# A change to a kernel

A Trainium2 kernel in Tile. Each change is traced through the code before it is run; then its result is given, and at the end why.

## The inputs

From the reference program:

~~~python
D_MODEL = 2048
BATCH = 1
SEQ = 1024
DEPTH = 1
CHUNK = 64
EPS = 1e-6
D_A = D_MODEL // 2
A_HEADS = 8
A_DK = D_A // A_HEADS
A_DV = D_A // A_HEADS
D_B = D_MODEL // 2
CONV_W = 3
N_BRANCH = 2
IN_SIZES = (D_A, D_A, D_A, D_A, D_B, D_B, D_B, D_B)
IN_COLS = sum(IN_SIZES)
kernel_name = "hgrn2_shortconv_gated_hybrid"
_drawn_inputs = setup_inputs
def setup_inputs(seed: int = 0) -> dict:
    key = jax.random.key(seed)
    ks = jax.random.split(key, 16)
    f32 = jnp.float32
    nrm = lambda k, shape, scale: (jax.random.normal(k, shape, f32) * scale)
    return {
        "x": nrm(ks[0], (BATCH, SEQ, D_MODEL), 1.0),
        "c": nrm(ks[1], (BATCH, D_MODEL), 1.0),
        "w_ada": nrm(ks[2], (DEPTH, D_MODEL, 3 * D_MODEL), D_MODEL ** -0.5),
        "b_ada": nrm(ks[3], (DEPTH, 3 * D_MODEL), 0.02),
        "g_pre": 1.0 + nrm(ks[4], (DEPTH, D_MODEL), 0.02),
        "w_in": nrm(ks[5], (DEPTH, D_MODEL, IN_COLS), D_MODEL ** -0.5),
        "lb_logits": nrm(ks[6], (DEPTH + 1, D_A), 0.1),
        "g_head_a": 1.0 + nrm(ks[7], (DEPTH, A_DV), 0.02),
        "conv_w": nrm(ks[8], (DEPTH, CONV_W, D_B), CONV_W ** -0.5),
        "conv_b": nrm(ks[9], (DEPTH, D_B), 0.02),
        "w_up_a": nrm(ks[10], (DEPTH, D_A, D_MODEL), D_A ** -0.5),
        "w_up_b": nrm(ks[11], (DEPTH, D_B, D_MODEL), D_B ** -0.5),
        "w_merge": nrm(ks[12], (DEPTH, D_MODEL, N_BRANCH * D_MODEL), D_MODEL ** -0.5),
        "b_merge": nrm(ks[13], (DEPTH, N_BRANCH * D_MODEL), 0.02),
        "w_o": nrm(ks[14], (DEPTH, D_MODEL, D_MODEL), D_MODEL ** -0.5),
        "g_post": 1.0 + nrm(ks[15], (DEPTH, D_MODEL), 0.02),
    }
def setup_inputs(seed=0):
    import zlib
    import numpy as np
    out = dict(_drawn_inputs(seed))
    spreads = {}
    factors = {'g_pre': 3.018,
     'lb_logits': 3.998,
     'g_head_a': 64.0,
     'conv_b': 37.842,
     'b_merge': 8.0,
     'g_post': 14.766}
    for name, (base, spread) in spreads.items():
        noise = np.random.default_rng([zlib.crc32(name.encode()), seed]).standard_normal(out[name].shape)
        drawn = base * np.exp(spread * noise) if base else spread * noise
        out[name] = __import__('jax').numpy.asarray(drawn.astype(out[name].dtype))
    for name, factor in factors.items():
        out[name] = (out[name] * factor).astype(out[name].dtype)
    return out
~~~

## The kernel

This version passes the check below.

~~~python
from contextlib import ExitStack
import concourse.bass as bass
import concourse.tile as tile
from concourse import mybir
from concourse.masks import make_identity
from concourse._compat import with_exitstack
F32 = mybir.dt.float32
F32R = mybir.dt.float32r
U8 = mybir.dt.uint8
AF = mybir.ActivationFunctionType
ALU = mybir.AluOpType
AX = mybir.AxisListType
P = 128
S = 1024
D = 2048
KT = D // P
HS = 512
NH = 8
CH = 64
EPS = 1e-6
@with_exitstack
def tile_hgrn2_shortconv_block(
    ctx: ExitStack,
    tc: tile.TileContext,
    x, c, w_ada, b_ada, g_pre, w_in, lb_logits, g_head_a, conv_w, conv_b,
    w_up_a, w_up_b, w_merge, b_merge, w_o, g_post, out,
):
    nc = tc.nc
    mult, add, sub = ALU.mult, ALU.add, ALU.subtract
    x = x[0]
    out = out[0]
    w_ada_v = w_ada[0].rearrange("(k p) (t e) -> p k t e", p=P, t=3)
    halves_v = lambda w: w[0].rearrange("(g two p) e -> p two g e", p=P, two=2)
    w_in_v, w_merge_v = halves_v(w_in), halves_v(w_merge)
    w_up_a_v, w_up_b_v = halves_v(w_up_a), halves_v(w_up_b)
    w_o_v = w_o[0].rearrange("(g two p) (q c e) -> p two g q c e", p=P, two=2, q=2, c=2)
    const = ctx.enter_context(tc.tile_pool(name="const", bufs=1))
    wp = ctx.enter_context(tc.tile_pool(name="wp", bufs=2))
    big = ctx.enter_context(tc.tile_pool(name="big", bufs=38, side="right"))
    dram = ctx.enter_context(tc.tile_pool(name="dram", bufs=1, space=bass.MemoryType.DRAM))
    psum = ctx.enter_context(tc.tile_pool(name="psum", bufs=4, space=bass.MemoryType.PSUM))
    NU = 48
    u_scr = [dram.tile([P, 3, HS], F32, name=f"u_scr{i}") for i in range(NU)]
    s_scr = [dram.tile([P, 2, S], F32, name=f"s_scr{i}") for i in range(NU)]
    hb_scr = [[dram.tile([P, S], F32, name=f"hb_scr{p}_{g}") for g in range(8)] for p in range(3)]
    y_scr = [dram.tile([P, S], F32, name=f"y_scr{i}") for i in range(16)]
    g_scr = [dram.tile([P, S], F32, name=f"g_scr{i}") for i in range(32)]
    pb_scr = [dram.tile([P, S], F32, name=f"pb_scr{i}") for i in range(16)]
    m_scr = [dram.tile([P, S], F32, name=f"m_scr{i}") for i in range(16)]
    t_scr = [[dram.tile([P, S], F32, name=f"t{n}_scr{i}") for i in range(8)] for n in range(4)]
    gg_scr = dram.tile([P, D], F32, name="gg_scr")
    def ps(tag, name):
        return psum.tile([P, HS], F32, tag=tag, name=name)
    def bigt(dt, name):
        return big.tile([P, S], dt, tag="big", name=name)
    def pair(name):
        return big.tile([P, 2, HS], F32R, tag="big", name=name)
    const.tile([P, 32], F32, name="pad")
    ident = const.tile([P, P], F32, name="ident")
    make_identity(nc, ident)
    rows_c = const.tile([16, P], F32, name="rows_c")
    nc.scalar.dma_start(out=rows_c, in_=c[0].rearrange("(n p) -> n p", p=P))
    rows_a = const.tile([80, P], F32, name="rows_a")
    rows_b = const.tile([49, P], F32, name="rows_b")
    b_rows = b_ada[0].rearrange("(n p) -> n p", p=P)
    nc.gpsimd.dma_start(out=rows_a[0:16], in_=g_pre[0].rearrange("(n p) -> n p", p=P))
    nc.gpsimd.dma_start(out=rows_a[16:48], in_=b_rows[0:32])
    nc.gpsimd.dma_start(out=rows_a[48:80], in_=b_merge[0].rearrange("(n p) -> n p", p=P))
    nc.gpsimd.dma_start(out=rows_b[0:24], in_=conv_w[0].rearrange("j (n p) -> (j n) p", p=P))
    nc.gpsimd.dma_start(out=rows_b[24:32], in_=conv_b[0].rearrange("(n p) -> n p", p=P))
    nc.gpsimd.dma_start(out=rows_b[32:48], in_=lb_logits.rearrange("r (n p) -> (r n) p", p=P))
    nc.gpsimd.dma_start(out=rows_b[48:49], in_=g_head_a)
    eps_t = const.tile([P, 1], F32, name="eps_t")
    nc.vector.memset(eps_t, EPS)
    ones = const.tile([P, P], F32, name="ones")
    nc.vector.memset(ones, 1.0)
    pc = ps("aux", "pc")
    nc.tensor.transpose(out=pc[:, 0:16], in_=rows_c, identity=ident[0:16, 0:16])
    c_act = const.tile([P, 16], F32, name="c_act")
    nc.scalar.activation(out=c_act, in_=pc[:, 0:16], func=AF.Exp, scale=-1.0)
    nc.vector.tensor_scalar(out=c_act, in0=c_act, scalar1=1.0, scalar2=None, op0=add)
    nc.vector.reciprocal(out=c_act, in_=c_act)
    nc.vector.tensor_mul(out=c_act, in0=pc[:, 0:16], in1=c_act)
    cols = const.tile([P, 80 + 49], F32, name="cols")
    nc.tensor.transpose(out=pc[:, 16:96], in_=rows_a, identity=ident[0:80, 0:80])
    nc.tensor.transpose(out=pc[:, 96:145], in_=rows_b, identity=ident[0:49, 0:49])
    nc.vector.tensor_copy(out=cols, in_=pc[:, 16:145])
    gpre_c = cols[:, 0:16]
    bshift_c = cols[:, 16:32]
    bscale_c = cols[:, 32:48]
    bm_c = cols[:, 48:80]
    cw_c = cols[:, 80:104]
    cb_c = cols[:, 104:112]
    gh_c = cols[:, 128:129]
    ones_r = const.tile([P, P], F32R, name="ones_r")
    nc.vector.tensor_copy(out=ones_r, in_=ones)
    ss = const.tile([P, 8, 2], F32, name="ss")
    rr = const.tile([P, 8], F32, name="rr")
    lo_h, hi_h = slice(0, HS), slice(HS, S)
    halves = [lo_h, hi_h]
    def mm3(o, ah, al, bh, bl, first, last, pin=False):
        mm = nc.tensor.matmul(o, ah, bh, start=first, stop=False, skip_group_check=True)
        if pin:
            tc.keep_in_program_order(mm)
        nc.tensor.matmul(o, ah, bl, start=False, stop=False, skip_group_check=True)
        nc.tensor.matmul(o, al, bh, start=False, stop=last, skip_group_check=True)
    def split_w(raw, shape=(8, P), out_t=None):
        if out_t is None:
            out_t = [wp.tile([P, *shape], F32R, tag=t, name=t) for t in ("w_hi", "w_lo")]
        hi, lo = out_t
        nc.scalar.copy(out=hi, in_=raw)
        nc.vector.tensor_sub(out=lo, in0=raw, in1=hi.bitcast(F32))
        return hi, lo
    def split_h(t, raw, eng):
        eng(out=t[:, 0], in_=raw)
        nc.vector.tensor_sub(out=t[:, 1], in0=raw, in1=t[:, 0].bitcast(F32))
    STAGES = ("p1", "p6", "p2", "p7", "p5", "p4", "p3")
    def factor(stage, he, ho, tmp):
        b11, b12, b21, b22 = he[:, lo_h], he[:, hi_h], ho[:, lo_h], ho[:, hi_h]
        v = nc.vector
        if stage == "p1":
            return b11
        if stage == "p6":
            v.tensor_sub(out=b11, in0=b12, in1=b11)
            t = tmp()
            v.tensor_sub(out=t, in0=b22, in1=b11)
            v.tensor_sub(out=b12, in0=b22, in1=b12)
            return t
        if stage == "p2":
            return b21
        if stage == "p7":
            return b12
        if stage == "p5":
            return b11
        if stage == "p4":
            t = tmp()
            v.tensor_sub(out=t, in0=b22, in1=b11)
            v.tensor_sub(out=b21, in0=t, in1=b21)
            return b21
        return b22
    def product(o, w, f, more=False, pin=False, gs=None):
        n = len(f)
        for g in gs or range(n):
            mm3(o, w[0][:, g], w[1][:, g], f[g][:, 0], f[g][:, 1], g == 0 and not more, g == n - 1, pin)
    ph_pool = tc.tile_pool(name="ph0", bufs=2)
    ph = ph_pool.__enter__()
    xrow = [[None] * 2 for _ in range(8)]
    xT = [None] * KT
    def load_x(si):
        for q in range(2):
            t = bigt(F32, f"x_{si}_{q}")
            nc.sync.dma_start(out=t, in_=x[si * P:(si + 1) * P, q * S:(q + 1) * S])
            xrow[si][q] = t
    def norm_x(si):
        for q in range(2):
            xq = xrow[si][q]
            junk = wp.tile([P, S], F32, tag="raw", name="junk", bufs=5)
            if q:
                nc.scalar.activation(out=junk, in_=xq, func=AF.Square, accum_out=ss[:, si, q:q + 1])
            else:
                nc.vector.scalar_tensor_tensor(out=junk, in0=xq, scalar=1.0, in1=xq, op0=mult, op1=mult, accum_out=ss[:, si, q:q + 1])
        rs = rr[:, si:si + 1]
        nc.vector.tensor_add(out=rs, in0=ss[:, si, 0:1], in1=ss[:, si, 1:2])
        nc.scalar.activation(out=rs, in_=rs, func=AF.Sqrt, scale=1.0 / D, bias=eps_t)
        nc.vector.reciprocal(out=rs, in_=rs)
        if si % 2:
            nc.vector.tensor_scalar(out=xrow[si][1], in0=xrow[si][1], scalar1=rs, scalar2=None, op0=mult)
        else:
            nc.scalar.activation(out=xrow[si][1], in_=xrow[si][1], func=AF.Copy, scale=rs)
        nc.gpsimd.tensor_scalar(out=xrow[si][0], in0=xrow[si][0], scalar1=rs, scalar2=0.0, op0=mult, op1=add)
    def transpose_x(hf):
        for k in range(KT):
            p = ps("mm", "px")
            for st in range(4):
                nc.tensor.transpose(out=p[:, st * P:(st + 1) * P],
                                    in_=xrow[hf * 4 + st][k // 8][:, (k % 8) * P:(k % 8 + 1) * P], identity=ident)
            if hf == 0:
                xT[k] = bigt(F32, f"xT_{k}")
            if k % 2:
                nc.vector.tensor_copy(out=xT[k][:, halves[hf]], in_=p)
            else:
                nc.scalar.copy(out=xT[k][:, halves[hf]], in_=p)
    a_c = const.tile([P, 16], F32, name="a_c")
    sh_c = const.tile([P, 16], F32, name="sh_c")
    n_ada = [0]
    def ada_load(t, q, k):
        n_ada[0] += 1
        if n_ada[0] % 3:
            raw = bigt(F32, "ada_raw").rearrange("p (k e) -> p k e", k=2)
        else:
            raw = ph.tile([P, 2, HS], F32, tag="ada", name="ada_raw", bufs=4)
        nc.sync.dma_start(out=raw, in_=w_ada_v[:, k:k + 2, t, q * HS:(q + 1) * HS])
        return raw
    def ada_pair(q):
        prow = ps("aux", "prow")
        row_p, row_v = (ph.tile([P, HS], F32, tag=t, name=t) for t in ("row_p", "row_v"))
        for k in range(0, KT, 2):
            sr, hr = ada_load(1, q, k), ada_load(0, q, k)
            for j in (k, k + 1):
                sc = c_act[:, j:j + 1]
                nc.tensor.matmul(prow[0:1, :], sc, sr[:, j - k, :], start=(j == 0), stop=(j == KT - 1))
                if j == 0:
                    nc.vector.tensor_scalar(out=row_v, in0=hr[:, 0, :], scalar1=sc, scalar2=None, op0=mult)
                else:
                    nc.vector.scalar_tensor_tensor(out=row_v, in0=hr[:, j - k, :], scalar=sc, in1=row_v, op0=mult, op1=add)
        nc.scalar.copy(out=row_p[0:1, :], in_=prow[0:1, :])
        pa = ps("aux", "pa")
        for n_p, row, c0 in ((1, row_p, 0), (P, row_v, 4)):
            for b in range(4):
                nc.tensor.matmul(pa[:, c0 + b:c0 + b + 1], row[0:n_p, b * P:(b + 1) * P], ones[0:n_p, 0:1],
                                 start=(b == 0 and c0 == 0), stop=(b == 3), skip_group_check=True)
        k4 = slice(4 * q, 4 * q + 4)
        nc.vector.tensor_add(out=a_c[:, k4], in0=pa[:, 0:4], in1=bscale_c[:, k4])
        nc.vector.scalar_tensor_tensor(out=a_c[:, k4], in0=a_c[:, k4], scalar=1.0, in1=gpre_c[:, k4], op0=add, op1=mult)
        nc.vector.tensor_add(out=sh_c[:, k4], in0=pa[:, 4:8], in1=bshift_c[:, k4])
    fa = {s: [None] * 8 for s in STAGES}
    keep = [None] * 4
    def factors_a(gs, vec=()):
        parts = []
        for g in gs:
            ke, ko = 2 * g, 2 * g + 1
            he, ho = xT[ke], xT[ko]
            if g % 2 == 0:
                keep[g // 2] = big.tile([P, 2, HS], F32, tag="big", name=f"keep{g // 2}")
            b11, b12, b21, b22 = he[:, lo_h], he[:, hi_h], ho[:, lo_h], keep[g // 2][:, g % 2]
            for o, i, k in ((he, he, ke), (b22, ho[:, hi_h], ko), (b21, b21, ko)):
                if g in vec:
                    nc.vector.tensor_scalar(out=o, in0=i, scalar1=a_c[:, k:k + 1], scalar2=sh_c[:, k:k + 1], op0=mult, op1=add)
                else:
                    nc.scalar.activation(out=o, in_=i, func=AF.Identity, scale=a_c[:, k:k + 1], bias=sh_c[:, k:k + 1])
            parts.append((g, b11, b12, b21, b22))
        def keep_f(s, g, raw):
            fa[s][g] = pair(f"f{s}_{g}")
            split_h(fa[s][g], raw, nc.scalar.copy)
        for g, b11, b12, b21, b22 in parts:
            keep_f("p1", g, b11)
        for g, b11, b12, b21, b22 in parts:
            nc.vector.tensor_sub(out=b12, in0=b22, in1=b12)
            nc.vector.tensor_add(out=b11, in0=b12, in1=b11)
            keep_f("p6", g, b11)
        for g, b11, b12, b21, b22 in parts:
            keep_f("p2", g, b21)
        for g, b11, b12, b21, b22 in parts:
            keep_f("p7", g, b12)
    def factors_b(g):
        xx = big.tile([P, 2, HS], F32, tag="big", name="xx")
        t2, b21 = fa["p6"][g].bitcast(F32), fa["p2"][g].bitcast(F32)
        b22 = keep[g // 2][:, g % 2]
        v = nc.vector
        v.tensor_add(out=xx[:, 0], in0=t2[:, 0], in1=t2[:, 1])
        v.tensor_add(out=xx[:, 1], in0=b21[:, 0], in1=b21[:, 1])
        v.tensor_sub(out=xx[:, 1], in0=xx[:, 0], in1=xx[:, 1])
        v.tensor_sub(out=xx[:, 0], in0=b22, in1=xx[:, 0])
        for n, raw in enumerate((xx[:, 0], xx[:, 1], b22)):
            t = pair(f"fb{n}_{g}")
            split_h(t, raw, nc.scalar.copy)
            nc.gpsimd.dma_start(out=hb_scr[n][g], in_=t.rearrange("p a b -> p (a b)").bitcast(F32))
    for si in range(8):
        load_x(si)
    for si in range(4):
        norm_x(si)
    transpose_x(0)
    for si in range(4, 8):
        norm_x(si)
    transpose_x(1)
    ada_pair(0)
    for q in range(1, 4):
        ada_pair(q)
        factors_a((2 * q - 2, 2 * q - 1))
    factors_a((6, 7), vec=(7,))
    ph_pool.__exit__(None, None, None)
    ph_pool = tc.tile_pool(name="ph1", bufs=1, reuse_waits="tile")
    ph = ph_pool.__enter__()
    units = [(w_in_v, (2 * j) * 1024 + i * P, (2 * j + 1) * 1024 + i * P) for i in range(NH) for j in range(4)]
    units += [(w_merge_v, 256 * m, 256 * m + P) for m in range(16)]
    def load_q(view, par, e0):
        raw = wp.tile([P, 8, P], F32, tag="raw", name="w_raw", bufs=5)
        nc.sync.dma_start(out=raw, in_=view[:, par, :, e0:e0 + P])
        return raw
    def unit_a(u):
        view, e1, e2 = units[u]
        a11, a21 = load_q(view, 0, e1), load_q(view, 0, e2)
        a22, a12 = load_q(view, 1, e2), load_q(view, 1, e1)
        o = ph.tile([P, 3, HS], F32, tag="o", name="o", bufs=2)
        s1, s2, s4 = (ph.tile([P, 8, P], F32, tag=f"s{n}", name=f"s{n}") for n in (1, 2, 4))
        px, py = ps("mm", "px"), ps("mm", "py")
        w1 = split_w(a11)
        if u:
            product(px, w1, fa["p1"])
        nc.vector.tensor_add(out=s1, in0=a21, in1=a22)
        nc.vector.tensor_sub(out=s2, in0=s1, in1=a11)
        nc.gpsimd.dma_start(out=s_scr[u][:, 0], in_=s1.rearrange("p a b -> p (a b)"))
        w6 = split_w(s2)
        if u == 0:
            for gs in (range(6), (6, 7)):
                product(px, w1, fa["p1"], pin=True, gs=gs)
                product(py, w6, fa["p6"], pin=True, gs=gs)
        nc.scalar.copy(out=o[:, 2], in_=px)
        if u:
            product(py, w6, fa["p6"])
        nc.vector.tensor_add(out=o[:, 1], in0=o[:, 2], in1=py)
        nc.vector.tensor_sub(out=s4, in0=a12, in1=s2)
        nc.gpsimd.dma_start(out=s_scr[u][:, 1], in_=s4.rearrange("p a b -> p (a b)"))
        product(px, split_w(a12), fa["p2"], more=True)
        nc.scalar.copy(out=o[:, 0], in_=px)
        nc.vector.tensor_sub(out=a21, in0=a11, in1=a21)
        product(py, split_w(a21), fa["p7"], more=True)
        nc.vector.tensor_add(out=o[:, 2], in0=o[:, 2], in1=py)
        nc.gpsimd.dma_start(out=u_scr[u], in_=o)
    gacc = [None]
    def gate_step(n):
        eb, kq = n // 8, n % 8
        raw = bigt(F32, "ga_raw").rearrange("p (k e) -> p k e", k=2)
        nc.sync.dma_start(out=raw, in_=w_ada_v[:, 2 * kq:2 * kq + 2, 2, eb * HS:(eb + 1) * HS])
        if kq == 0:
            gacc[0] = bigt(F32, "gacc")
        acc = gacc[0][:, lo_h]
        for j in range(2):
            k = 2 * kq + j
            if k == 0:
                nc.vector.tensor_scalar(out=acc, in0=raw[:, 0, :], scalar1=c_act[:, 0:1], scalar2=None, op0=mult)
            else:
                nc.vector.scalar_tensor_tensor(out=acc, in0=raw[:, j, :], scalar=c_act[:, k:k + 1], in1=acc, op0=mult, op1=add)
        if kq == 7:
            pg = ps("aux", "pg")
            nc.tensor.matmul(pg, ones, acc, start=True, stop=True)
            bg = bigt(F32, "bg")
            e0 = eb * HS
            nc.gpsimd.dma_start(out=bg[:, lo_h], in_=b_ada[:, 2 * D + e0:2 * D + e0 + HS].to_broadcast([P, HS]))
            nc.gpsimd.dma_start(out=bg[:, hi_h], in_=g_post[:, e0:e0 + HS].to_broadcast([P, HS]))
            gg = gacc[0][:, hi_h]
            nc.vector.tensor_add(out=gg, in0=pg, in1=bg[:, lo_h])
            nc.vector.tensor_mul(out=gg, in0=gg, in1=bg[:, hi_h])
            nc.gpsimd.dma_start(out=gg_scr[:, e0:e0 + HS], in_=gg)
    def sums_o(g):
        b11, b12, b21, b22 = (bigt(F32, "wo").rearrange("p (a b) -> p a b", a=2) for _ in range(4))
        for t, par, c in ((b12, 0, 1), (b22, 1, 1), (b11, 0, 0), (b21, 1, 0)):
            nc.sync.dma_start(out=t, in_=w_o_v[:, par, g, :, c, :])
        v = nc.vector
        v.tensor_sub(out=b22, in0=b22, in1=b12)
        v.tensor_sub(out=b12, in0=b12, in1=b11)
        v.tensor_add(out=b11, in0=b22, in1=b11)
        v.tensor_sub(out=b21, in0=b11, in1=b21)
        for n, t in enumerate((b12, b11, b22, b21)):
            nc.gpsimd.dma_start(out=t_scr[n][g], in_=t.rearrange("p a b -> p (a b)"))
    for u in range(NU):
        unit_a(u)
        if u < 16:
            if u % 2 == 0:
                factors_b(u // 2)
        elif u < 32:
            gate_step(2 * u - 32)
            gate_step(2 * u - 31)
        elif u % 2 == 0:
            sums_o((u - 32) // 2)
    ph_pool.__exit__(None, None, None)
    ph_pool = tc.tile_pool(name="ph2", bufs=1, reuse_waits="tile")
    ph = ph_pool.__enter__()
    fb = {s: [None] * 8 for s in ("p5", "p4", "p3")}
    for n, s in enumerate(("p5", "p4", "p3")):
        for g in range(8):
            fb[s][g] = pair(f"f{s}_{g}")
            nc.gpsimd.dma_start(out=fb[s][g].rearrange("p a b -> p (a b)").bitcast(F32), in_=hb_scr[n][g])
    third = (ph.tile([P, 8, P], F32R, name="hi3"), big.tile([P, 8, P], F32R, tag="big", name="lo3"))
    n_b = [0]
    def split_b(raw):
        n_b[0] += 1
        return split_w(raw, out_t=third if n_b[0] % 3 == 0 else None)
    def load_b(u):
        view, e1, e2 = units[u]
        s1, s4 = (wp.tile([P, 8, P], F32, tag="raw", name="s_raw", bufs=5) for _ in range(2))
        nc.sync.dma_start(out=s1.rearrange("p a b -> p (a b)"), in_=s_scr[u][:, 0])
        a22 = load_q(view, 1, e2)
        d1, d2 = bigt(F32, "d1"), bigt(F32, "d2")
        nc.sync.dma_start(out=d2[:, lo_h], in_=u_scr[u][:, 2])
        nc.sync.dma_start(out=s4.rearrange("p a b -> p (a b)"), in_=s_scr[u][:, 1])
        nc.sync.dma_start(out=d1.rearrange("p (a b) -> p a b", a=2), in_=u_scr[u][:, 0:2])
        return {"p5": s1, "p4": a22, "p3": s4, "d": (d1, d2)}
    scan_m = ph.tile([P, HS], F32, name="scan_m")
    nc.vector.memset(scan_m, 1.0)
    nc.vector.memset(scan_m.rearrange("p (c t) -> p c t", t=CH)[:, :, 0:1], 0.0)
    cmask_f = ph.tile([P, P], F32, name="cmask_f")
    nc.gpsimd.memset(cmask_f, 1.0)
    nc.gpsimd.affine_select(
        out=cmask_f, in_=cmask_f, pattern=[[1, P]], compare_op=ALU.is_ge,
        fill=0.0, base=0, channel_multiplier=-1,
    )
    nc.gpsimd.memset(cmask_f[0:CH, CH:P], 0.0)
    cmask = ph.tile([P, 4, P], U8, name="cmask")
    for j in range(4):
        nc.vector.tensor_copy(out=cmask[:, j, :], in_=cmask_f)
    sc_buf = [ph.tile([P, 4, P], F32, name=f"sc_buf{i}") for i in range(2)]
    for t in sc_buf:
        nc.gpsimd.memset(t, 0.0)
    lbt = const.tile([P, 6, 8], F32, name="lbt")
    noml = const.tile([P, 8], F32, name="noml")
    lb_c, oml_c = lbt[:, 4, :], lbt[:, 5, :]
    l0, l1 = cols[:, 112:120], cols[:, 120:128]
    nc.vector.tensor_max(lbt[:, 0, :], l0, l1)
    nc.vector.tensor_sub(lbt[:, 1, :], l0, lbt[:, 0, :])
    nc.vector.tensor_sub(lbt[:, 2, :], l1, lbt[:, 0, :])
    nc.scalar.activation(out=lbt[:, 1:3, :], in_=lbt[:, 1:3, :], func=AF.Exp)
    nc.vector.tensor_add(lbt[:, 3, :], lbt[:, 1, :], lbt[:, 2, :])
    nc.vector.reciprocal(out=lbt[:, 3, :], in_=lbt[:, 3, :])
    nc.vector.tensor_mul(lbt[:, 4, :], lbt[:, 1, :], lbt[:, 3, :])
    nc.vector.tensor_scalar(out=lbt[:, 5, :], in0=lbt[:, 4, :], scalar1=-1.0, scalar2=1.0, op0=mult, op1=add)
    nc.vector.tensor_scalar(out=noml, in0=lbt[:, 5, :], scalar1=-1.0, scalar2=None, op0=mult)
    slots = {}
    def wide(tag):
        if tag not in slots:
            slots[tag] = bigt(F32, tag)
        return slots[tag]
    for tag in ("lf", "b", "e1", "e2", "e3", "vn", "zs"):
        wide(tag)
    def small(name, dt=F32):
        return ph.tile([P, HS], dt, tag="m", name=name, bufs=5)
    class Head:
        def __init__(self, hd):
            self.hd = hd
        def f(self, sig):
            hd = self.hd
            nc.scalar.activation(out=sig, in_=sig, func=AF.Sigmoid)
            lf, b, e1, e2, e3 = wide("lf"), wide("b"), wide("e1"), wide("e2"), wide("e3")
            dec = ph.tile([P, S // CH, 1], F32, tag="dec", name="dec")
            nc.scalar.activation(out=lf, in_=sig, func=AF.Ln, scale=oml_c[:, hd:hd + 1], bias=lb_c[:, hd:hd + 1])
            nc.vector.tensor_scalar(out=sig, in0=sig, scalar1=noml[:, hd:hd + 1], scalar2=oml_c[:, hd:hd + 1], op0=mult, op1=add)
            for hs in halves:
                nc.vector.tensor_tensor_scan(out=b[:, hs], data0=scan_m, data1=lf[:, hs], initial=0.0, op0=mult, op1=add)
            self.dec, self.sig = dec, sig
            self.e1, self.e2, self.e3, self.eb = e1, e2, e3, b
        def f2(self):
            e1, e2, e3, b = self.e1, self.e2, self.e3, self.eb
            b3, e23, e33 = (t.rearrange("p (c t) -> p c t", t=CH) for t in (b, e2, e3))
            nch = S // CH
            nc.vector.tensor_sub(out=e33, in0=b3[:, :, CH - 1:CH].to_broadcast([P, nch, CH]), in1=b3)
            nc.vector.tensor_sub(out=e23, in0=b3, in1=b3[:, :, CH // 2 - 1:CH // 2].to_broadcast([P, nch, CH]))
            nc.scalar.activation(out=e3, in_=e3, func=AF.Exp)
            nc.scalar.activation(out=e1, in_=e2, func=AF.Exp)
            nc.scalar.activation(out=e2, in_=e2, func=AF.Exp, scale=-1.0)
            nc.scalar.activation(out=b, in_=b, func=AF.Exp)
        def f3(self):
            e2, e3, sig, dec = self.e2, self.e3, self.sig, self.dec
            b3 = self.eb.rearrange("p (c t) -> p c t", t=CH)
            nc.vector.tensor_mul(out=e3, in0=e3, in1=sig)
            nc.vector.tensor_mul(out=e2, in0=e2, in1=sig)
            nc.gpsimd.tensor_copy(out=dec, in_=b3[:, :, CH - 1:CH])
            d2 = dec.rearrange("p (b two) x -> p b two x", two=2)
            decp = ph.tile([P, S // P, 1], F32, tag="decp", name="decp")
            nc.gpsimd.tensor_mul(out=decp, in0=d2[:, :, 0], in1=d2[:, :, 1])
            self.dec, self.decp = d2, decp
        def q(self, src):
            for t in (self.e1, self.eb):
                nc.vector.tensor_mul(out=t, in0=t, in1=src)
        def flip(self, dst, src):
            for hf in range(2):
                p = ps("aux", "pk")
                for j in range(4):
                    nc.tensor.transpose(out=p[:, j * P:(j + 1) * P], in_=src[:, hf * HS + j * P:hf * HS + (j + 1) * P], identity=ident)
                nc.scalar.copy(out=dst[:, halves[hf]], in_=p)
        def k_nat(self):
            self.flip(self.e3, self.e3)
        def v(self, src):
            self.vn = wide("vn")
            self.flip(self.vn, src)
        def z(self, src):
            self.zs = wide("zs")
            nc.scalar.activation(out=self.zs, in_=src, func=AF.Sigmoid)
            nc.vector.tensor_mul(out=self.zs, in0=self.zs, in1=src)
        def scores(self):
            px = [ps("aux", "sc0"), ps("aux", "sc1")]
            pc = ps("aux", "scx")
            for blk in range(8):
                hf, c0 = blk // 4, (blk % 4) * P
                bs = slice(blk * P, (blk + 1) * P)
                t0, t1 = slice(blk * P, blk * P + CH), slice(blk * P + CH, blk * P + P)
                nc.tensor.matmul(px[hf][:, c0:c0 + P], self.e2[:, bs], self.e1[:, bs], start=blk % 4 == 0, stop=blk % 4 == 3, skip_group_check=True)
                nc.tensor.matmul(pc[0:CH, blk * CH:(blk + 1) * CH], self.e3[:, t0], self.eb[:, t1], start=blk == 0, stop=blk == 7, skip_group_check=True)
            for hf in range(2):
                nc.vector.copy_predicated(out=sc_buf[hf].rearrange("p a b -> p (a b)"),
                                          mask=cmask.rearrange("p a b -> p (a b)"), data=px[hf])
                nc.scalar.copy(out=sc_buf[hf][0:CH, :, CH:P], in_=pc[0:CH, hf * 256:hf * 256 + 256].rearrange("p (a b) -> p a b", b=CH))
            k4, q4 = (t.rearrange("p (b two t) -> p b two t", two=2, t=CH) for t in (self.e3, self.eb))
            nc.vector.tensor_mul(out=k4[:, :, 0], in0=k4[:, :, 0], in1=self.dec[:, :, 1].to_broadcast([P, 8, CH]))
            nc.vector.tensor_mul(out=q4[:, :, 1], in0=q4[:, :, 1], in1=self.dec[:, :, 0].to_broadcast([P, 8, CH]))
        def states(self):
            st = ph.tile([P, 7, P], F32, tag="st", name="st")
            pd = [ps("aux", "pd0"), ps("aux", "pd1")]
            for b in range(7):
                bs = slice(b * P, (b + 1) * P)
                nc.tensor.matmul(pd[b // 4][:, (b % 4) * P:(b % 4 + 1) * P], self.e3[:, bs], self.vn[:, bs],
                                 start=(b % 4 == 0), stop=(b in (3, 6)), skip_group_check=True)
            for b in range(7):
                dsc = pd[b // 4][:, (b % 4) * P:(b % 4 + 1) * P]
                if b == 0:
                    nc.vector.tensor_copy(out=st[:, 0, :], in_=dsc)
                else:
                    nc.vector.scalar_tensor_tensor(out=st[:, b, :], in0=st[:, b - 1, :], scalar=self.decp[:, b, :], in1=dsc, op0=mult, op1=add)
            self.st = st
        def o(self):
            self.po = [ps("aux", "po0"), ps("aux", "po1")]
            self.sq = []
            for hf in range(2):
                po = self.po[hf]
                for j in range(4):
                    b = hf * 4 + j
                    nc.tensor.matmul(po[:, j * P:(j + 1) * P], self.vn[:, b * P:(b + 1) * P], sc_buf[hf][:, j, :],
                                     start=(j == 0), stop=False, skip_group_check=True)
                for j in range(4):
                    b = hf * 4 + j
                    if b > 0:
                        nc.tensor.matmul(po[:, j * P:(j + 1) * P], self.st[:, b - 1, :], self.eb[:, b * P:(b + 1) * P],
                                         start=False, stop=(j == 3), skip_group_check=True)
                sq = small("sq")
                nc.scalar.activation(out=sq, in_=po, func=AF.Square)
                hi, lo = small("sqh", F32R), small("sql", F32R)
                nc.gpsimd.tensor_copy(out=hi, in_=sq)
                nc.vector.tensor_sub(out=lo, in0=sq, in1=hi.bitcast(F32))
                self.sq.append((hi, lo))
        def norm(self):
            rs = []
            for hf in range(2):
                pss = ps("aux", "pss")
                nc.tensor.matmul(pss, ones_r, self.sq[hf][0], start=True, stop=False)
                nc.tensor.matmul(pss, ones_r, self.sq[hf][1], start=False, stop=True)
                r = small("r")
                nc.scalar.activation(out=r, in_=pss, func=AF.Ln, scale=1.0 / P, bias=eps_t)
                rs.append(r)
            for hf in range(2):
                r, zs = rs[hf], self.zs[:, halves[hf]]
                nc.scalar.activation(out=r, in_=r, func=AF.Exp, scale=-0.5)
                nc.vector.scalar_tensor_tensor(out=r, in0=self.po[hf], scalar=gh_c, in1=r, op0=mult, op1=mult)
                nc.vector.tensor_mul(out=zs, in0=zs, in1=r)
            nc.gpsimd.dma_start(out=y_scr[self.hd], in_=self.zs)
    class Conv:
        def __init__(self, ct, d_bb, d_cc):
            self.ct, self.bb, self.cc = ct, d_bb, d_cc
        def first(self, d_vb):
            ct = self.ct
            u = ph.tile([P, S + 2], F32, tag="u", name="u")
            nc.gpsimd.memset(u[:, 0:2], 0.0)
            nc.vector.tensor_mul(out=u[:, 2:S + 2], in0=self.cc, in1=d_vb)
            y = self.y = wide("lf")
            nc.vector.tensor_scalar(out=y, in0=u[:, 0:S], scalar1=cw_c[:, ct:ct + 1], scalar2=cb_c[:, ct:ct + 1], op0=mult, op1=add)
            for j in (1, 2):
                nc.vector.scalar_tensor_tensor(out=y, in0=u[:, j:j + S], scalar=cw_c[:, j * 8 + ct:j * 8 + ct + 1], in1=y, op0=mult, op1=add)
        def last(self, d_zb):
            y = self.y
            nc.vector.tensor_mul(out=y, in0=y, in1=self.bb)
            nc.vector.tensor_mul(out=y, in0=y, in1=d_zb)
            nc.scalar.activation(out=d_zb, in_=d_zb, func=AF.Sigmoid)
            nc.vector.tensor_mul(out=y, in0=y, in1=d_zb)
            nc.gpsimd.dma_start(out=y_scr[8 + self.ct], in_=y)
    later = []
    now = {}
    def done(u, d1, d2):
        if u >= 32:
            def gates():
                for j, t in enumerate((d1, d2)):
                    et = 2 * (u - 32) + j
                    nc.scalar.activation(out=t, in_=t, func=AF.Sigmoid, bias=bm_c[:, et:et + 1])
                    nc.gpsimd.dma_start(out=g_scr[et], in_=t)
            later.append(gates)
            return
        i, j = u // 4, u % 4
        if j == 0:
            hd = now["hd"] = Head(i)
            later.extend([lambda: hd.f(d2), hd.f2, lambda: (hd.f3(), hd.q(d1))])
            return
        hd = now["hd"]
        if j == 1:
            later.extend([lambda: hd.v(d1), lambda: hd.z(d2), hd.scores])
        elif j == 2:
            now["cv"] = Conv(i, d1, d2)
            later.extend([hd.k_nat, hd.states])
        else:
            cv = now["cv"]
            later.extend([lambda: cv.first(d1), lambda: (cv.last(d2), hd.o()), hd.norm])
    seq = [(u, s) for u in range(NU) for s in ("p5", "p4", "p3")]
    ready, loaded = [], {}
    def ahead(n):
        if n < len(seq):
            u, s = seq[n]
            if s == "p5":
                loaded[u] = load_b(u)
            ready.append(split_b(loaded[u][s]))
    ahead(0)
    ahead(1)
    for n, (u, s) in enumerate(seq):
        ahead(n + 2)
        w = ready.pop(0)
        d1, d2 = loaded[u]["d"]
        if s == "p5":
            pz, pw = ps("mm", "pz"), ps("mm", "pw")
            product(pz, w, fb[s])
            nc.vector.tensor_add(out=d2[:, hi_h], in0=d2[:, lo_h], in1=pz)
        elif s == "p4":
            product(pw, w, fb[s])
            nc.vector.tensor_sub(out=d2[:, lo_h], in0=d2[:, lo_h], in1=pw)
        else:
            product(pz, w, fb[s], more=True)
            nc.vector.tensor_add(out=d1[:, hi_h], in0=d1[:, hi_h], in1=pz)
        if later:
            later.pop(0)()
        if s == "p3":
            done(u, d1, d2)
    for f in later:
        f()
    ph_pool.__exit__(None, None, None)
    ph_pool = tc.tile_pool(name="ph3", bufs=1, reuse_waits="tile")
    ph = ph_pool.__enter__()
    def up(view, y0, g0, finish):
        ys = []
        for i in range(8):
            t = bigt(F32, f"y{i}")
            nc.sync.dma_start(out=t, in_=y_scr[y0 + i])
            ys.append(t)
        tmp = lambda: ph.tile([P, HS], F32, tag="t", name="t2", bufs=2)
        fy = {}
        for s in STAGES:
            fy[s] = []
            for g in range(4):
                raw = factor(s, ys[2 * g], ys[2 * g + 1], tmp)
                t = pair(f"y{s}_{g}")
                split_h(t, raw, nc.scalar.copy)
                fy[s].append(t)
        for du in range(8):
            raws = []
            for par in range(2):
                raw = wp.tile([P, 4, 2, P], F32, tag="raw", name="w_raw", bufs=5)
                nc.sync.dma_start(out=raw.rearrange("p g c e -> p g (c e)"), in_=view[:, par, :, du * 256:(du + 1) * 256])
                raws.append(raw)
            a11, a21 = raws[0][:, :, 0], raws[0][:, :, 1]
            a12, a22 = raws[1][:, :, 0], raws[1][:, :, 1]
            gs = []
            for j in range(2):
                t = bigt(F32, "g")
                nc.gpsimd.dma_start(out=t, in_=g_scr[g0 + 2 * du + j])
                gs.append(t)
            s1, s2, s3, s4 = (ph.tile([P, 4, P], F32, tag=f"s{n}", name=f"s{n}") for n in (1, 2, 3, 4))
            two = [[wp.tile([P, 2, 4, P], F32R, tag=t, name=t) for t in ("w_hi", "w_lo")] for _ in range(4)]
            n_two = [0]
            def sp(raw):
                n = n_two[0]
                n_two[0] += 1
                return split_w(raw, out_t=[t[:, n % 2] for t in two[n // 2]])
            px, py, pz, pw = ps("mm", "px"), ps("mm", "py"), ps("mm", "pz"), ps("mm", "pw")
            o2 = ph.tile([P, S], F32, tag="o2", name="o2")
            ut = ph.tile([P, HS], F32, tag="ut", name="ut")
            v = nc.vector
            product(px, sp(a11), fy["p1"])
            v.tensor_add(out=s1, in0=a21, in1=a22)
            v.tensor_sub(out=s2, in0=s1, in1=a11)
            nc.scalar.copy(out=o2[:, lo_h], in_=px)
            product(py, sp(s2), fy["p6"])
            v.tensor_sub(out=s3, in0=a11, in1=a21)
            v.tensor_sub(out=s4, in0=a12, in1=s2)
            v.tensor_add(out=ut, in0=o2[:, lo_h], in1=py)
            product(px, sp(a12), fy["p2"], more=True)
            v.tensor_mul(out=gs[0][:, lo_h], in0=gs[0][:, lo_h], in1=px)
            product(py, sp(s3), fy["p7"], more=True)
            v.tensor_add(out=o2[:, lo_h], in0=o2[:, lo_h], in1=py)
            product(pz, sp(s1), fy["p5"])
            v.tensor_add(out=o2[:, hi_h], in0=o2[:, lo_h], in1=pz)
            product(pw, sp(a22), fy["p4"])
            v.tensor_sub(out=o2[:, lo_h], in0=o2[:, lo_h], in1=pw)
            v.tensor_mul(out=gs[1], in0=gs[1], in1=o2)
            product(pz, sp(s4), fy["p3"], more=True)
            v.tensor_add(out=ut, in0=ut, in1=pz)
            v.tensor_mul(out=gs[0][:, hi_h], in0=gs[0][:, hi_h], in1=ut)
            finish(du, gs)
    def keep_b(du, gs):
        for j in range(2):
            nc.gpsimd.dma_start(out=pb_scr[2 * du + j], in_=gs[j])
    def merge(du, gs):
        for j in (1, 0):
            t = bigt(F32, "pb")
            nc.sync.dma_start(out=t, in_=pb_scr[2 * du + j])
            nc.vector.tensor_add(out=gs[j], in0=gs[j], in1=t)
            nc.gpsimd.dma_start(out=m_scr[2 * du + j], in_=gs[j])
    up(w_up_b_v, 8, 16, keep_b)
    up(w_up_a_v, 0, 0, merge)
    ph_pool.__exit__(None, None, None)
    ph_pool = tc.tile_pool(name="ph4", bufs=1, reuse_waits="tile")
    ph = ph_pool.__enter__()
    gg = ph.tile([P, D], F32, name="gg")
    nc.gpsimd.dma_start(out=gg, in_=gg_scr)
    ms = []
    for k in range(KT):
        t = bigt(F32, f"m{k}")
        nc.sync.dma_start(out=t, in_=m_scr[k])
        ms.append(t)
    sso = const.tile([P, 8, 4], F32, name="sso")
    ro = const.tile([P, 8], F32, name="ro")
    og = [[None] * 2 for _ in range(8)]
    def out_tile(si, cp):
        if og[si][cp] is None:
            og[si][cp] = big.tile([P, 2, HS], F32, tag="big", name=f"og{si}_{cp}")
        return og[si][cp]
    def left(s, g, ts):
        me, mo = ms[2 * g], ms[2 * g + 1]
        a11, a21, a12, a22 = me[:, lo_h], me[:, hi_h], mo[:, lo_h], mo[:, hi_h]
        v = nc.vector
        if s in ("p1", "p2", "p4"):
            return {"p1": a11, "p2": a12, "p4": a22}[s][:, ts]
        if s == "p7":
            v.tensor_sub(out=a11, in0=a11, in1=a21)
            return a11
        t = ph.tile([P, HS], F32, tag="t", name="t2", bufs=2)
        if s == "p3":
            t = t[:, 0:ts.stop - ts.start]
            v.tensor_sub(out=t, in0=a12[:, ts], in1=a22[:, ts])
            v.tensor_add(out=t, in0=t, in1=a11[:, ts])
            return t
        v.tensor_add(out=t, in0=a21, in1=a22)
        if s == "p6":
            v.tensor_sub(out=t, in0=t, in1=a11)
        return t
    def right(s, g):
        raw = wp.tile([P, 2, HS], F32, tag="raw", name="w_raw", bufs=5)
        if s in ("p1", "p2", "p3"):
            par, c = {"p1": (0, 0), "p2": (1, 0), "p3": (1, 1)}[s]
            nc.sync.dma_start(out=raw, in_=w_o_v[:, par, g, :, c, :])
        else:
            n = ("p5", "p6", "p7", "p4").index(s)
            nc.sync.dma_start(out=raw.rearrange("p a b -> p (a b)"), in_=t_scr[n][g])
        return raw
    def mm6(oa, ob, ah, al, bh, bl, first, last):
        for a, b, st, sp in ((ah, bh, first, False), (ah, bl, False, False), (al, bh, False, last)):
            for c, o in enumerate((oa, ob)):
                nc.tensor.matmul(o, a, b[:, c], start=st, stop=sp, skip_group_check=True)
    def square(si, cp, cc):
        junk = ph.tile([P, HS], F32, tag="junk", name="junk")
        n = 2 * cp + cc
        nc.scalar.activation(out=junk, in_=og[si][cp][:, cc], func=AF.Square, accum_out=sso[:, si, n:n + 1])
    def finish(si):
        rs = ro[:, si:si + 1]
        nc.vector.tensor_reduce(out=rs, in_=sso[:, si, :], axis=AX.X, op=add)
        nc.scalar.activation(out=rs, in_=rs, func=AF.Sqrt, scale=1.0 / D, bias=eps_t)
        nc.vector.reciprocal(out=rs, in_=rs)
        for cp in range(2):
            xr = bigt(F32, "xr")
            nc.gpsimd.dma_start(out=xr, in_=x[si * P:(si + 1) * P, cp * S:(cp + 1) * S])
            o = og[si][cp].rearrange("p a b -> p (a b)")
            nc.vector.scalar_tensor_tensor(out=xr, in0=o, scalar=rs, in1=xr, op0=mult, op1=add)
            (nc.sync, nc.scalar)[cp].dma_start(out=out[si * P:(si + 1) * P, cp * S:(cp + 1) * S], in_=xr)
    def gain(si, cp, cc):
        t = og[si][cp][:, cc]
        nc.vector.tensor_mul(out=t, in0=t, in1=gg[:, (2 * cp + cc) * HS:(2 * cp + cc + 1) * HS])
    def take(s, t, cp, p):
        v = nc.vector
        o1, o2 = out_tile(t, cp), out_tile(4 + t, cp)
        if s == "p1":
            nc.scalar.copy(out=o1[:, 0], in_=p)
        elif s == "p6":
            v.tensor_add(out=o1[:, 1], in0=o1[:, 0], in1=p)
        elif s == "p7":
            v.tensor_add(out=o2[:, 0], in0=o1[:, 1], in1=p)
        elif s == "p5":
            v.tensor_add(out=o2[:, 1], in0=o2[:, 0], in1=p)
            v.tensor_add(out=o1[:, 1], in0=o1[:, 1], in1=p)
        elif s == "p4":
            v.tensor_sub(out=o2[:, 0], in0=o2[:, 0], in1=p)
        elif s == "p2":
            v.tensor_add(out=o1[:, 0], in0=o1[:, 0], in1=p)
        else:
            v.tensor_add(out=o1[:, 1], in0=o1[:, 1], in1=p)
    done = {"p5": (4, 1), "p4": (4, 0), "p2": (0, 0), "p3": (0, 1)}
    groups = [(s, (0, 1, 2, 3)) for s in ("p1", "p6", "p7", "p5", "p4", "p2")] + [("p3", (0, 1)), ("p3", (2, 3))]
    steps = [(s, tiles, g) for s, tiles in groups for g in range(8)]
    def prepare(s, tiles, g):
        n = len(tiles) * P
        lt = ph.tile([P, 2, HS], F32R, tag="lt", name="lt", bufs=3)
        split_h(lt[:, :, 0:n], left(s, g, slice(tiles[0] * P, (tiles[-1] + 1) * P)), nc.scalar.copy)
        return (lt, *split_w(right(s, g), shape=(2, HS)))
    def complete(si, cp, cc):
        square(si, cp, cc)
        gain(si, cp, cc)
    later = []
    ready = prepare(*steps[0])
    for n, (s, tiles, g) in enumerate(steps):
        lt, wh, wl = ready
        if g == 0:
            po = {(t, cp): ps(("aux", "mm")[t // 2], f"po{t}_{cp}") for t in tiles for cp in range(2)}
        if n + 1 < len(steps):
            ready = prepare(*steps[n + 1])
        for j, t in enumerate(tiles):
            tl = slice(j * P, (j + 1) * P)
            mm6(po[t, 0], po[t, 1], lt[:, 0, tl], lt[:, 1, tl], wh, wl, g == 0, g == 7)
        for f in later[:2]:
            f()
        later = later[2:]
        if g == 7:
            for (t, cp), p in po.items():
                take(s, t, cp, p)
            if s in done:
                si, cc = done[s]
                for t in tiles:
                    later += [(lambda si=si + t, cp=cp, cc=cc: complete(si, cp, cc)) for cp in range(2)]
                    if s in ("p4", "p3"):
                        later.append(lambda si=si + t: finish(si))
    for f in later:
        f()
    ph_pool.__exit__(None, None, None)
_INS = ['x', 'c', 'w_ada', 'b_ada', 'g_pre', 'w_in', 'lb_logits', 'g_head_a', 'conv_w', 'conv_b',
        'w_up_a', 'w_up_b', 'w_merge', 'b_merge', 'w_o', 'g_post']
_OUTS = [((1, 1024, 2048), 'float32')]
def kernel(**inputs):
    import numpy as _np
    import concourse.bacc as _bacc
    import concourse.tile as _tile
    from concourse import mybir as _mybir
    from concourse.bass_utils import run_bass_kernel_spmd as _run
    nc = _bacc.Bacc("TRN2", target_bir_lowering=False, num_devices=1, dynamic_dma_scratch_size=2048)
    arrays, args = {}, []
    for name in _INS:
        a = _np.ascontiguousarray(inputs[name])
        arrays[f"in_{name}_dram"] = a
        args.append(nc.dram_tensor(f"in_{name}_dram", a.shape, _mybir.dt.from_np(a.dtype), kind="ExternalInput").ap())
    for i, (shape, dtype) in enumerate(_OUTS):
        dt = _mybir.dt.from_np(_np.dtype(dtype))
        args.append(nc.dram_tensor(f"out_{i}_dram", shape, dt, kind="ExternalOutput").ap())
    with _tile.TileContext(nc, schedule_with_timeline_sim=True) as tc:
        tile_hgrn2_shortconv_block(tc, *args)
    r = _run(nc, [arrays], core_ids=[0])
    got = tuple(r.results[0][f"out_{i}_dram"] for i in range(len(_OUTS)))
    return got[0]
~~~

## The check

Each version is built for the chip and then run in the instruction-level simulator with its race detector on. The run must end, and the outputs must be finite and agree with the reference within bounds. A version can fail by a data race, a semaphore race, a deadlock, NaN or inf, wrong values, a read of memory that it has not written, or a refusal by the build. The simulator fills memory that was never written with NaN and refuses most reads of bytes that still belong to an earlier tile. Tile gives a tile its slot at its first write; tiles of one tag take their slots in the order in which the code first writes them, while other ready work may be reordered; a deadlock over slots is found when the kernel is built. The race detector takes semaphore waits and drains, with what follows from them, as order. Queue order serves between TensorE's matmuls and transposes, except in the row-tile case below; on another engine it does not order a compute instruction's write after an earlier compute instruction's read, whatever the distance. It also counts as data races, when nothing orders them, two engines on one PSUM bank and 32-partition quadrant, reads included; two matmuls from different row tiles of one tiling mode into one bank and quadrant; and two Pool instructions in which different Q7 cores both read or both write the same 16 partitions, the cores being counted from each operand's start partition. A wait on an engine's compute instruction covers its earlier compute instructions. Most reads of SBUF or PSUM bytes last written under another tensor's name are refused, padding included.

## Change 1, to the kernel above

~~~diff
--- before.py
+++ after.py
@@ -98,6 +98,8 @@
     rr = const.tile([P, 8], F32, name="rr")
     lo_h, hi_h = slice(0, HS), slice(HS, S)
     halves = [lo_h, hi_h]
+    def load(o, i):
+        tc.keep_in_program_order(nc.sync.dma_start(out=o, in_=i))
     def mm3(o, ah, al, bh, bl, first, last, pin=False):
         mm = nc.tensor.matmul(o, ah, bh, start=first, stop=False, skip_group_check=True)
         if pin:
@@ -149,7 +151,7 @@
     def load_x(si):
         for q in range(2):
             t = bigt(F32, f"x_{si}_{q}")
-            nc.sync.dma_start(out=t, in_=x[si * P:(si + 1) * P, q * S:(q + 1) * S])
+            load(t, x[si * P:(si + 1) * P, q * S:(q + 1) * S])
             xrow[si][q] = t
     def norm_x(si):
         for q in range(2):
@@ -185,15 +187,15 @@
     n_ada = [0]
     def ada_load(t, q, k):
         n_ada[0] += 1
-        if n_ada[0] % 3:
+        if n_ada[0] % 5:
             raw = bigt(F32, "ada_raw").rearrange("p (k e) -> p k e", k=2)
         else:
-            raw = ph.tile([P, 2, HS], F32, tag="ada", name="ada_raw", bufs=4)
-        nc.sync.dma_start(out=raw, in_=w_ada_v[:, k:k + 2, t, q * HS:(q + 1) * HS])
+            raw = ph.tile([P, 2, HS], F32, tag="ada", name="ada_raw", bufs=3)
+        load(raw, w_ada_v[:, k:k + 2, t, q * HS:(q + 1) * HS])
         return raw
     def ada_pair(q):
         prow = ps("aux", "prow")
-        row_p, row_v = (ph.tile([P, HS], F32, tag=t, name=t) for t in ("row_p", "row_v"))
+        row_p, row_v = (ph.tile([P, HS], F32, tag=t, name=t, bufs=n) for t, n in (("row_p", 1), ("row_v", 2)))
         for k in range(0, KT, 2):
             sr, hr = ada_load(1, q, k), ada_load(0, q, k)
             for j in (k, k + 1):
@@ -255,6 +257,55 @@
             t = pair(f"fb{n}_{g}")
             split_h(t, raw, nc.scalar.copy)
             nc.gpsimd.dma_start(out=hb_scr[n][g], in_=t.rearrange("p a b -> p (a b)").bitcast(F32))
+    units = [(w_in_v, (2 * j) * 1024 + i * P, (2 * j + 1) * 1024 + i * P) for i in range(NH) for j in range(4)]
+    units += [(w_merge_v, 256 * m, 256 * m + P) for m in range(16)]
+    def load_q(view, par, e0, pin=True):
+        raw = wp.tile([P, 8, P], F32, tag="raw", name="w_raw", bufs=5)
+        (load if pin else nc.sync.dma_start)(raw, view[:, par, :, e0:e0 + P])
+        return raw
+    def load_a(u):
+        view, e1, e2 = units[u]
+        return [load_q(view, *a) for a in ((0, e1), (0, e2), (1, e2), (1, e1))]
+    third_a = []
+    def split_a(u, n, raw):
+        if not third_a:
+            third_a.extend((ph.tile([P, 8, P], F32R, name="hi3a"), big.tile([P, 8, P], F32R, tag="big", name="lo3a")))
+        return split_w(raw, out_t=third_a if (4 * u + n) % 3 == 2 else None)
+    def unit_a(u, raws):
+        a11, a21, a22, a12 = raws
+        o = ph.tile([P, 3, HS], F32, tag="o", name="o", bufs=2)
+        s4, s1, s2 = (ph.tile([P, 8, P], F32, tag=f"s{n}", name=f"s{n}") for n in (4, 1, 2))
+        px, py = ps("mm", "px"), ps("mm", "py")
+        v = nc.vector
+        w1 = split_a(u, 0, a11)
+        if u:
+            product(px, w1, fa["p1"])
+        v.tensor_add(out=s1, in0=a21, in1=a22)
+        v.tensor_sub(out=s2, in0=s1, in1=a11)
+        nc.gpsimd.dma_start(out=s_scr[u][:, 0], in_=s1.rearrange("p a b -> p (a b)"))
+        w6 = split_a(u, 1, s2)
+        if u == 0:
+            w2 = split_a(u, 2, a12)
+            yield
+            p2 = ps("mm", "p2")
+            for gs in (range(6), (6, 7)):
+                for p, w, f in ((px, w1, "p1"), (py, w6, "p6"), (p2, w2, "p2")):
+                    product(p, w, fa[f], pin=True, gs=gs)
+        nc.scalar.copy(out=o[:, 2], in_=px)
+        if u:
+            product(py, w6, fa["p6"])
+        v.tensor_add(out=o[:, 1], in0=o[:, 2], in1=py)
+        v.tensor_sub(out=s4, in0=a12, in1=s2)
+        nc.gpsimd.dma_start(out=s_scr[u][:, 1], in_=s4.rearrange("p a b -> p (a b)"))
+        if u:
+            product(px, split_a(u, 2, a12), fa["p2"], more=True)
+            nc.scalar.copy(out=o[:, 0], in_=px)
+        else:
+            v.tensor_add(out=o[:, 0], in0=o[:, 2], in1=p2)
+        v.tensor_sub(out=a21, in0=a11, in1=a21)
+        product(py, split_a(u, 3, a21), fa["p7"], more=True)
+        v.tensor_add(out=o[:, 2], in0=o[:, 2], in1=py)
+        nc.gpsimd.dma_start(out=u_scr[u], in_=o)
     for si in range(8):
         load_x(si)
     for si in range(4):
@@ -265,53 +316,22 @@
     transpose_x(1)
     ada_pair(0)
     for q in range(1, 4):
+        if q == 3:
+            raws = load_a(0)
         ada_pair(q)
         factors_a((2 * q - 2, 2 * q - 1))
-    factors_a((6, 7), vec=(7,))
     ph_pool.__exit__(None, None, None)
     ph_pool = tc.tile_pool(name="ph1", bufs=1, reuse_waits="tile")
     ph = ph_pool.__enter__()
-    units = [(w_in_v, (2 * j) * 1024 + i * P, (2 * j + 1) * 1024 + i * P) for i in range(NH) for j in range(4)]
-    units += [(w_merge_v, 256 * m, 256 * m + P) for m in range(16)]
-    def load_q(view, par, e0):
-        raw = wp.tile([P, 8, P], F32, tag="raw", name="w_raw", bufs=5)
-        nc.sync.dma_start(out=raw, in_=view[:, par, :, e0:e0 + P])
-        return raw
-    def unit_a(u):
-        view, e1, e2 = units[u]
-        a11, a21 = load_q(view, 0, e1), load_q(view, 0, e2)
-        a22, a12 = load_q(view, 1, e2), load_q(view, 1, e1)
-        o = ph.tile([P, 3, HS], F32, tag="o", name="o", bufs=2)
-        s1, s2, s4 = (ph.tile([P, 8, P], F32, tag=f"s{n}", name=f"s{n}") for n in (1, 2, 4))
-        px, py = ps("mm", "px"), ps("mm", "py")
-        w1 = split_w(a11)
-        if u:
-            product(px, w1, fa["p1"])
-        nc.vector.tensor_add(out=s1, in0=a21, in1=a22)
-        nc.vector.tensor_sub(out=s2, in0=s1, in1=a11)
-        nc.gpsimd.dma_start(out=s_scr[u][:, 0], in_=s1.rearrange("p a b -> p (a b)"))
-        w6 = split_w(s2)
-        if u == 0:
-            for gs in (range(6), (6, 7)):
-                product(px, w1, fa["p1"], pin=True, gs=gs)
-                product(py, w6, fa["p6"], pin=True, gs=gs)
-        nc.scalar.copy(out=o[:, 2], in_=px)
-        if u:
-            product(py, w6, fa["p6"])
-        nc.vector.tensor_add(out=o[:, 1], in0=o[:, 2], in1=py)
-        nc.vector.tensor_sub(out=s4, in0=a12, in1=s2)
-        nc.gpsimd.dma_start(out=s_scr[u][:, 1], in_=s4.rearrange("p a b -> p (a b)"))
-        product(px, split_w(a12), fa["p2"], more=True)
-        nc.scalar.copy(out=o[:, 0], in_=px)
-        nc.vector.tensor_sub(out=a21, in0=a11, in1=a21)
-        product(py, split_w(a21), fa["p7"], more=True)
-        nc.vector.tensor_add(out=o[:, 2], in0=o[:, 2], in1=py)
-        nc.gpsimd.dma_start(out=u_scr[u], in_=o)
+    first = unit_a(0, raws)
+    next(first)
+    factors_a((6, 7), vec=(7,))
+    next(first, None)
     gacc = [None]
     def gate_step(n):
         eb, kq = n // 8, n % 8
         raw = bigt(F32, "ga_raw").rearrange("p (k e) -> p k e", k=2)
-        nc.sync.dma_start(out=raw, in_=w_ada_v[:, 2 * kq:2 * kq + 2, 2, eb * HS:(eb + 1) * HS])
+        load(raw, w_ada_v[:, 2 * kq:2 * kq + 2, 2, eb * HS:(eb + 1) * HS])
         if kq == 0:
             gacc[0] = bigt(F32, "gacc")
         acc = gacc[0][:, lo_h]
@@ -335,7 +355,7 @@
     def sums_o(g):
         b11, b12, b21, b22 = (bigt(F32, "wo").rearrange("p (a b) -> p a b", a=2) for _ in range(4))
         for t, par, c in ((b12, 0, 1), (b22, 1, 1), (b11, 0, 0), (b21, 1, 0)):
-            nc.sync.dma_start(out=t, in_=w_o_v[:, par, g, :, c, :])
+            load(t, w_o_v[:, par, g, :, c, :])
         v = nc.vector
         v.tensor_sub(out=b22, in0=b22, in1=b12)
         v.tensor_sub(out=b12, in0=b12, in1=b11)
@@ -344,15 +364,17 @@
         for n, t in enumerate((b12, b11, b22, b21)):
             nc.gpsimd.dma_start(out=t_scr[n][g], in_=t.rearrange("p a b -> p (a b)"))
     for u in range(NU):
-        unit_a(u)
+        if u:
+            for _ in unit_a(u, load_a(u)):
+                pass
         if u < 16:
             if u % 2 == 0:
                 factors_b(u // 2)
-        elif u < 32:
-            gate_step(2 * u - 32)
-            gate_step(2 * u - 31)
-        elif u % 2 == 0:
-            sums_o((u - 32) // 2)
+        if 10 <= u < 26:
+            gate_step(2 * u - 20)
+            gate_step(2 * u - 19)
+        elif u in range(26, 42, 2):
+            sums_o((u - 26) // 2)
     ph_pool.__exit__(None, None, None)
     ph_pool = tc.tile_pool(name="ph2", bufs=1, reuse_waits="tile")
     ph = ph_pool.__enter__()
@@ -370,7 +392,7 @@
         view, e1, e2 = units[u]
         s1, s4 = (wp.tile([P, 8, P], F32, tag="raw", name="s_raw", bufs=5) for _ in range(2))
         nc.sync.dma_start(out=s1.rearrange("p a b -> p (a b)"), in_=s_scr[u][:, 0])
-        a22 = load_q(view, 1, e2)
+        a22 = load_q(view, 1, e2, pin=False)
         d1, d2 = bigt(F32, "d1"), bigt(F32, "d2")
         nc.sync.dma_start(out=d2[:, lo_h], in_=u_scr[u][:, 2])
         nc.sync.dma_start(out=s4.rearrange("p a b -> p (a b)"), in_=s_scr[u][:, 1])
~~~

### Trace

**Step 1. The hunks.**
- `load(o, i)`: a sync DMA wrapped in `tc.keep_in_program_order`.
- `load_x`: uses `load`; `big` tiles.
- `ada_load`: four of five raws from `big` (formerly two of three); tag "ada" falls to 3 slots; pinned.
- `ada_pair`: `row_p` has 1 slot, `row_v` 2.
- `units`, `load_q`, `unit_a` move up; `load_a` and `split_a` are new. `third_a` is a new pair: `hi3a` in `ph`, `lo3a` in `big`. Unit 0 becomes three pinned products with PSUM `p2`, split by a `yield`.
- Main sequence: `load_a(0)` before `ada_pair(3)`; `factors_a((6, 7))` between the two halves of unit 0.
- `gate_step` and `sums_o`: pinned loads into `big`.
- Unit loop: gates at u = 10..25, sums at u = 26, 28, .., 40.
- `load_b`: `pin=False`.

**Step 2. Phase 0 loads.** Are there enough slots for the pinned order? When `ada_pair(0)` starts, `big` holds 16 `xT` tiles once the x rows are transposed, leaving 22. By `ada_pair(3)` it holds `fa` for g 0..3 (16), `keep` 2, and `xT` 8 to 15 (8): 26, leaving 12 for raws, which are freed as the matmuls and vector multiplies consume them. `load_a(0)` takes 4 of the 5 "raw" slots, whose earlier users are the `junk` tiles of `norm_x`, all finished by program order. The loads can proceed.

**Step 3. `row_p` with one slot.** `nc.scalar.copy(out=row_p[0:1, :], ...)` for q = 1 waits for the `pa` matmuls of q = 0, which depend on nothing later. Closed.

**Step 4. Unit 0 as a generator.** `next(first)` runs to the `yield`: splits 0 and 1 take the two `w_hi`/`w_lo` slots, and split 2, since (0 + 2) % 3 == 2, takes `third_a`. At that time `ph` is `ph1`, so `hi3a` belongs to the pool that stays open. `next(first, None)` finishes the unit. Each of px, py and p2 gets `start` at g = 0 and its own "mm" bank (3 of 4). Then `v.tensor_add(out=o[:, 0], in0=o[:, 2], in1=p2)` adds P1 and P2, with only one PSUM input. The later p7 product with `more=True` accumulates in py where the bits are set. Values hold.

**Step 5. SBUF room.** `ph1` now: o 2 x 6144, s1/s2/s4 3 x 4096, hi3a 4096, in all 28672 bytes. `ph2`, open beside the same pools in the passing code: 2048 + 512 + 512 + 8192/2 + 4096 + 64 + 32 + 3584 + 4104 + 10240 = 29288 before padding. The peak is not raised, so space is not the trouble.

**Step 6. Slots of "big" during `factors_a((6, 7))`.** Live before it: `fa` for g 0..5 is 24, `keep` 3, `xT` 12..15 is 4, `lo3a` 1: 32. `keep[3]` makes 33. The p1 pairs make 35, the p6 pairs 37, the p2 pair of g = 6 makes 38. Its split frees `xT[13]`, since b21 is the odd tile's last use; p2 of g = 7 takes that, frees `xT[15]`, and p7 of g = 6 takes that. p7 of g = 6 then frees `xT[12]` for g = 7. It fits exactly, with no slot to spare.

**Step 7. Slots of "big" at `factors_b(0)`.** This call follows unit 0. Live: `fa` 4 stages x 8 = 32; `keep` 4, each still to be read by `b22 = keep[g // 2][:, g % 2]` (`keep[0]` by g = 0 and 1); `lo3a` 1, rewritten and read up to unit 47. That is 37 of `bufs=38`. In the kernel before, it was 36.

`xx` is first written by `v.tensor_add(out=xx[:, 0], ...)`: 38. Then `t = pair(f"fb{n}_{g}")` is first written by the scalar copy from `xx[:, 0]`: a 39th. `xx` cannot be released, because n = 1 reads `xx[:, 1]` into a further tile, after this one in tag order. `keep[0]` is not released before `factors_b(1)`, whose `xx` also stands later in the tag order. Formerly the first `t` took slot 38 and the second passed through it in turn.

**Step 8. Can something else free a slot?** Could the scheduler run the units ahead? Units 1 to 47 allocate nothing from "big", so they need not wait on `fb0_0`. After unit 47 the p1 tiles and `lo3a` would be free, and `fb0_0` would get a slot. So the count alone does not finish the argument.

The pinned loads decide. At u = 10 `gate_step(0)` runs `load(raw, w_ada_v[...])`, where `raw = bigt(F32, "ga_raw")`. That tile is first written by this load, and its turn in tag "big" comes after `fb0_0` and all the tiles of `factors_b` 0 to 5. Every `load_q` of unit 11 is also a `load`, and stands after it in the code. `tc.keep_in_program_order` therefore holds the loads of units 11 to 47 behind the `ga_raw` load.

The ring: `fb0_0` needs a slot; the p1, p7 and `lo3a` slots come free only after unit 47; unit 47's weights wait behind the `ga_raw` load; `ga_raw` waits for its turn behind `fb0_0`. The p6 and p2 tiles have the same last readers. No ordering of the rest breaks this. The body of `keep_in_program_order` is not printed; its name is taken at its word.

**Step 9. Remaining places.** `gate_step` from u = 10 overlaps `keep[3]`: 32 + 1 + 1 plus ga_raw, gacc and bg would fit if reached. `sums_o` needs 32 + 1 + 4 = 37, also fine. The `load_b` loads are unpinned as formerly. On races, tile dependencies cover `lo3a` and `hi3a` between splits and products.

**Step 10. Weighing.** The only fault found is over slots: `lo3a` occupies the slot that the `fb` pairs passed through, and the pinned gate loads shut the one way round. It follows from counts rather than from timing, so the forecast is that the build finds the slot deadlock at `factors_b(0)` before any value is computed. The doubt left is the unseen exact effect of the pin.

Verdict before the run: it deadlocks (chance of passing: 5 in 100).

### Result

The version deadlocked.

~~~text
DeadlockException: Deadlock detected!
Tile fb0_0_1262 (needed by I-1263, InstTensorCopy from kernel.py::117) is waiting for a slot of tag 'big' of pool 'big' (bufs=38); all of that tag's slots are held by fp1_0_822, fp1_1_825, fp1_2_937, fp1_3_940, fp1_4_1060, fp1_5_1063, fp1_6_1120, fp1_7_1123, fp2_0_838, fp2_1_841, fp2_2_953, fp2_3_956, fp2_4_1076, fp2_5_1079, fp2_6_1136, fp2_7_1139, fp6_0_830, fp6_1_835, fp6_2_945, fp6_3_950, fp6_4_1068, fp6_5_1073, fp6_6_1128, fp6_7_1133, fp7_0_844, fp7_1_847, fp7_2_959, fp7_3_962, fp7_4_1082, fp7_5_1085, fp7_6_1142, fp7_7_1145, keep0_815, keep1_930, keep2_1053, keep3_1113, lo3a_1099, xx_1257.
If the tiles on a line above must be live at the same time, raise bufs= for their tag or give some of them another tag.
  line 844, in kernel: with _tile.TileContext(nc, schedule_with_timeline_sim=True) as tc:
~~~

## Trying a fix

Steps 7 and 8 found it: fb0_0_1262 is the 39th claimant of bufs=38, held by 32 fa tiles, four keeps, lo3a_1099 and xx_1257. The repair gives lo3a a fresh tile per third split, released after its product, since ph1 lacks room for another 4096 bytes.

~~~diff
--- before.py
+++ after.py
@@ -267,9 +267,8 @@
         view, e1, e2 = units[u]
         return [load_q(view, *a) for a in ((0, e1), (0, e2), (1, e2), (1, e1))]
-    third_a = []
     def split_a(u, n, raw):
-        if not third_a:
-            third_a.extend((ph.tile([P, 8, P], F32R, name="hi3a"), big.tile([P, 8, P], F32R, tag="big", name="lo3a")))
-        return split_w(raw, out_t=third_a if (4 * u + n) % 3 == 2 else None)
+        if (4 * u + n) % 3 != 2:
+            return split_w(raw)
+        return split_w(raw, out_t=(ph.tile([P, 8, P], F32R, tag="hi3a", name="hi3a"), big.tile([P, 8, P], F32R, tag="big", name="lo3a")))
     def unit_a(u, raws):
         a11, a21, a22, a12 = raws
~~~

Unit 0's lo3a ends with its p2 product, so factors_b(0) needs 36 plus xx and one fb tile: 38. Later units hold 37 at most beside lo3a, and sums_o holds 36 between units. In code order every claim finds a slot, and SBUF totals stay unchanged. The factors_a((6, 7)) peak still uses all 38. The remaining risk is a race or second fault hidden by the build failure. Chance of passing: 85 in 100.

The patched version passed the check.

The run confirms that `fb0_0` gets its slot once `lo3a` is released, with the pinned loads left as they were; the patched version was not run on a chip.

"Later units hold 37 at most beside lo3a" counts one too many: at most 36 stand beside it, 37 with it, and `factors_b(1)` needs 38 after its release.

The patch cures the fault and keeps the third pair. It gives up some run-ahead: each new `lo3a` waits its turn in `big`.

## Why change 1 failed

The deciding rule comes from the check: tiles of one tag are first written in code order, and a deadlock over slots is found when the kernel is built. A tile rewritten until unit 47 keeps its slot against every earlier claim of the tag, unless the units can run ahead of that claim.

Before the change no `lo3a` existed: 36 holders, `xx` and one `fb` tile made 38. That the pinned `ga_raw` load shuts off the run-ahead remains likely.

On a chip. The build stops while the instructions are being ordered, so no program exists and nothing reaches a chip.

The trace in hindsight. Step 7 decided it, and its count holds. Step 6 recounts to 38 at its tightest and 37 afterwards; Step 5 recounts to 28672 and 29288.

Step 8 rests on a body that is not printed: the effect of the pin is taken from its name. The first result confirms that no slot came free, but does not name the `ga_raw` load, so that link stays likely. The patched version passes with every pinned load in place, so the pins needed no change once `lo3a` could be released. Step 10's forecast that the build would stop is confirmed; its doubt about the pin is not settled by either run.

To carry over. When a change gives a long-lived tile the tag of a full pool, count the tag's holders at the tightest later allocation, here `factors_b`, with every tile still to be read. Then check whether anything, such as loads pinned in program order, shuts off the run-ahead that could free a slot.
